# A change to a kernel

A Trainium2 kernel in raw Bass. Each change is traced through the code before it is run; then its result is given, and at the end why.

## The inputs

From the reference program:

~~~python
D_MODEL = 1024
BATCH = 1
SEQ = 256
DEPTH = 2
ATTN_HEADS = 8
ATTN_KV_HEADS = 2
ATTN_HEAD_DIM = D_MODEL // ATTN_HEADS
ATTN_WIDTH = ATTN_HEADS * ATTN_HEAD_DIM
ATTN_KV_WIDTH = ATTN_KV_HEADS * ATTN_HEAD_DIM
ATTN_ROT_DIM = ATTN_HEAD_DIM // 4
IDX_HEADS = 8
IDX_DIM = 64
IDX_ROT_DIM = IDX_DIM // 4
INDEX_TOPK = 256
Q_BLOCK = 128
ROPE_THETA = 500000.0
GDN_HEADS = 8
GDN_DK = 128
GDN_DV = 128
GDN_QK_WIDTH = GDN_HEADS * GDN_DK
GDN_WIDTH = GDN_HEADS * GDN_DV
GDN_QKV_WIDTH = 2 * GDN_QK_WIDTH + GDN_WIDTH
CONV_K = 4
CHUNK = 64
N_BRANCH = 2
NORM_EPS = 1e-6
IN_SPLITS = [
    ATTN_WIDTH,
    ATTN_KV_WIDTH,
    ATTN_KV_WIDTH,
    ATTN_WIDTH,
    IDX_HEADS * IDX_DIM,
    IDX_DIM,
    IDX_HEADS,
    GDN_QKV_WIDTH,
    GDN_WIDTH,
    GDN_HEADS,
    GDN_HEADS,
    N_BRANCH * D_MODEL,
]
IN_COLS = sum(IN_SPLITS)
IN_SPLIT_IDX = [sum(IN_SPLITS[:i + 1]) for i in range(len(IN_SPLITS) - 1)]
N_MIXERS = 4
HEADS_PER_GROUP = 4
NSA_HEADS = HEADS_PER_GROUP
def setup_inputs(seed=0):
    out = dict(first_inputs(seed))
    for name, value in second_inputs(seed + 1).items():
        if name != "x":
            out[name + "_2"] = value
    return out
def setup_inputs(seed=0):
    import zlib
    import numpy as np
    out = dict(_drawn_inputs(seed))
    spreads = {}
    factors = {'gdn_norm_gain': 2.714,
     'nsa_qk_gain_2': 4.113,
     'diff_qk_gain_2': 3.167,
     'gla_norm_2': 3.37,
     'hgrn_norm_2': 3.337,
     'ple_norm_2': 38.636,
     'diff_lambda_2': 4.219,
     'diff_norm_2': 5.619,
     'norm_ffn_2': 3.002}
    for name, (base, spread) in spreads.items():
        noise = np.random.default_rng([zlib.crc32(name.encode()), seed]).standard_normal(out[name].shape)
        drawn = base * np.exp(spread * noise) if base else spread * noise
        out[name] = __import__('jax').numpy.asarray(drawn.astype(out[name].dtype))
    for name, factor in factors.items():
        out[name] = (out[name] * factor).astype(out[name].dtype)
    return out
~~~

## The kernel

This version passes the check below. Parts that the changes do not touch are left out, as marked.

~~~python
import math
from contextlib import ExitStack
import numpy as np
import concourse.bass as bass
from concourse import mybir
P = 128
S = 256
T = S // P
D = 1024
KD = D // P
DEPTH = 2
F32 = mybir.dt.float32
# ... lines 13 to 26 left out
W_P1B = GATE0 - ZB0
HD = 64
(NQ0, KC0, KS0, VS0, KW0, VW0, NG0, DQ0, DK0, DV0, GQ0, GK0, GV0, GLR0, GOG0, RQ0, RF0, RI0, ROG0, COLS2) = (
    0, 256, 384, 448, 512, 576, 640, 652, 908, 1164, 1420, 1548, 1676, 1932, 1948, 2204, 2460, 2716, 2972, 3228)
NCMP, CMP_L, CMP_S = 15, 32, 16
FF = 3584
NE = 8
PLE = 256
LEVELS = 7
RING = 7
# ... lines 37 to 46 stand in the diff
    ctx = ExitStack()
    with ctx:
        sems = {}
        def sem(name):
            if name not in sems:
                sems[name] = ctx.enter_context(nc.semaphore(name))
            return sems[name]
        CHAINS = {
            "cmp_by_tensor": ("cmp_hT", "cmp_kv", "cmp_kT", "cmp_scores", "cmp_pT", "cmp_out"),
            "cmp_by_scalar": ("cmp_silu", "cmp_ksq", "cmp_kroot", "cmp_kT_out", "cmp_scaled", "cmp_exp", "cmp_pT_out"),
# ... lines 57 to 64 left out
        CHAINED = {name: (chain, i, len(names)) for chain, names in CHAINS.items() for i, name in enumerate(names)}
# ... lines 66 to 74 left out
        x_t = sb("x", T * D)
        X = x_t[:, :].rearrange("p (t d) -> p t d", t=T)
        ht_t = sb("hT", KD * S)
        HT = ht_t[:, :].rearrange("p (k s) -> p k s", k=KD)
        xn_t = sb("xn", T * D)
        XN = xn_t[:, :].rearrange("p (t d) -> p t d", t=T)
        mix_t = sb("mix", T * D)
        MIX = mix_t[:, :].rearrange("p (t d) -> p t d", t=T)
        ring = sb("ring", RING * HALF)
        ident_t = sb("ident", P)
        IDENT = ident_t[:, :]
# ... lines 86 to 109 left out
        GAINC = cols_t[:, 0:64]
        TAPS = cols_t[:, 64:256].rearrange("p (l k c) -> p l k c", l=DEPTH, k=CONV)
        rows_t = sb("param_rows", 2440)
        at = [0]
        def rows(n):
            at[0] += n
            return rows_t[:, at[0] - n:at[0]]
        R_GDN = rows(DEPTH * DK)
        R_KI = rows(DEPTH * IDX_D)
        R_DT = rows(DEPTH * GH)
        R_EA = rows(DEPTH * GH)
        R_NSA = rows(DEPTH * 4 * HD)
        R_DQK = rows(DEPTH * 2 * 32)
        R_LAM = rows(DEPTH * 4 * 32)
        R_DN = rows(DEPTH * HD)
        R_GLAN = rows(DEPTH * HD)
        R_HGN = rows(DEPTH * HD)
        CMPPOS = rows(DEPTH * CMP_L)
        GLAB = rows(DEPTH)
# ... lines 129 to 143 left out
        w2_t = sb("cmp_w2", DEPTH * 2 * 2 * HD)
        W2 = w2_t[:, :].rearrange("p (l j k n) -> p l j k n", l=DEPTH, j=2, k=2)
        router_t = sb("router", KD * NE)
        ROUTER = router_t[:, :].rearrange("p (k e) -> p k e", k=KD)
        AREA = 22720
        area = sb("area", AREA)
        def view(a, n):
            assert a + n <= AREA
            return area[:, a:a + n]
        psum = ctx.enter_context(nc.psum_tensor("psum", [P, 8, 512], F32))
        PS = psum[:, :, :]
# ... lines 155 to 171 left out
        WOVEN = ("p1", "zb", "gate")
        TILES, LOADS = [], []
        def half_view(n, shape):
            k, w = shape
            r = slot_of(n)
            return ring[:, r * HALF:r * HALF + k * w].rearrange("p (k w) -> p k w", k=k)
        def kview(w):
            return w.rearrange("(k p) n -> p k n", p=P)
        def tile(group, w, c0, n, evac, nk=KD):
            per = nk if nk * n <= HALF else nk // 2
            first = len(LOADS)
            for k in range(0, nk, per):
                LOADS.append(((per, n), [(None, kview(w)[:, k:k + per, c0:c0 + n])]))
            bank = 0 if group[0] in WOVEN else 2 * (len(TILES) % 2)
            TILES.append(dict(group=group, n=n, c0=c0, evac=evac, first=first, halves=nk // per, per=per, nk=nk,
                              end=len(LOADS), bank=bank))
        def span(group, w, c0, c1, evac, nk=KD):
# ... lines 189 to 192 left out
        for L in range(DEPTH):
            w = A["w_in"][L]
# ... lines 195 to 198 left out
            span(("gate", L), w, GATE0, COLS1, "act")
            span(("out", L), A["w_out"][L], 0, D, "dve")
        for L in range(DEPTH):
            span(("u", L), A["w_in_2"][L], 0, COLS2, "act")
            CMPW[L] = len(LOADS)
            for q in range(4):
                src = A["nsa_cmp_w1_2"][L].rearrange("j (l d) n -> j d l n", d=HD)
                LOADS.append(((8, 256), [(j, src[j, :, 8 * q:8 * q + 8, :]) for j in range(2)]))
            span(("out2", L), A["w_out_2"][L], 0, D, "dve")
            if L % 2 == 0:
                for c in range(0, FF, 512):
                    tile(("ffn", L), A["ffn_w_gate_2"][0], c, 512, "act")
                    tile(("ffn", L), A["ffn_w_up_2"][0], c, 512, "dve")
                DOWN[L] = len(LOADS)
                for k in range(0, FF // P, 2):
                    LOADS.append(((2, D), [(None, kview(A["ffn_w_down_2"][0])[:, k:k + 2, :])]))
            else:
                MOE0 = len(LOADS)
                MOE1 = MOE0 + NE * PER_EXPERT
                for _ in range(NE * PER_EXPERT):
                    LOADS.append(None)
            span(("pg", L), A["ple_w_gate_2"][L], 0, D, "act")
            span(("pp", L), A["ple_w_proj_2"][L], 0, D, "dve", PLE // P)
        def slot_of(n):
            return (n - MOE1 if n >= MOE1 else n - MOE0) % RING
        LANDED, counts = [], [0] * RING
        for n, load in enumerate(LOADS):
# ... lines 226 to 240 stand in the diff
            kind = TILES[g]["evac"]
            return "gemm_out_" + kind, sum(1 for d in TILES[:g + 1] if d["evac"] == kind)
        def acc(g):
            return PS[:, TILES[g]["bank"]:TILES[g]["bank"] + 2, :]
        def landed(eng, n):
            eng.wait_ge(sem(f"landed{slot_of(n)}"), LANDED[n])
        def used(n):
            return n + 1
        def gemm_begin(pe, g):
# ... lines 250 to 253 left out
        def gemm_steps(pe, gs, lhs, whole=None):
            for g in gs:
                d = TILES[g]
                gemm_begin(pe, g)
                for h in range(d["halves"]):
# ... lines 259 to 262 left out
                    w = half_view(n, (d["per"], d["n"]))
                    for k in range(d["per"]):
                        kk = h * d["per"] + k
# ... lines 266 to 268 left out
                        if (k + 1) % max(1, d["per"] // 4) == 0:
                            if k == d["per"] - 1:
                                last.then_inc(sem("weights_used"), 1)
# ... lines 272 to 275 left out
        def weave(main, other, n_main, n_other):
            done = 0
            for i in range(n_main):
                next(main)
                while (done + 1) * n_main <= (i + 1) * n_other:
                    next(other)
                    done += 1
            assert next(main, "end") == "end" and next(other, "end") == "end"
        def weave_tensor(main, other, n_main, n_other):
            done = 0
            for i in range(n_main):
                due = 4 * (i + 1) * n_other // n_main
                open_end = 4 * (i * n_other // n_main + 1)
                while next(main) == "gap":
# ... lines 290 to 292 left out
                while done < due:
                    next(other)
                    done += 1
            assert next(main, "end") == "end" and next(other, "end") == "end"
        def ht_lhs(k, t):
            return HT[:, k, t * P:(t + 1) * P]
        def transposes(blocks, bank0):
            for b, block in enumerate(blocks):
                for t in range(T):
                    src = block(t)
                    m = src.shape[1]
                    last = nc.tensor.transpose(PS[0:m, bank0 + b // 2, (b % 2) * S + t * P:(b % 2) * S + (t + 1) * P],
                                               src, IDENT)
            return last
        def bc(ap, shape):
            return ap.to_broadcast(shape)
# ... lines 309 to 318 left out
        def norm_dve(s, n, gain):
            s.eng.wait_ge(sem("norm_sums"), n + 1)
            s.after(nc.vector.tensor_scalar(MSQ, SS, 1.0 / D, EPS, ALU.mult, ALU.add).then_inc(sem("norm_means"), 1), "norm_means")
# ... lines 322 to 329 left out
            if gain is not None:
                for half in range(2):
                    s.eng.wait_ge(sem("norm_transposed"), told.get("ht_ready", 0) + 1)
                    ks = slice(4 * half, 4 * half + 4)
# ... lines 334 to 341 left out
        U = view(0, T * (QKV0)).rearrange("p (t c) -> p t c", t=T)
# ... lines 343 to 345 left out
        def proj1_pe(pe, L):
# ... lines 347 to 359 left out
            for i, g in enumerate(group("qkv", L)):
# ... lines 361 to 364 left out
                for j in range(4):
                    for k in range(KD):
# ... lines 367 to 373 left out
                        if j == 3 and k % 4 == 3:
                            last.then_inc(sem("weights_used"), 1)
# ... lines 376 to 381 left out
        def proj1_act(s, L):
# ... lines 383 to 394 left out
            for j, g in enumerate(group("qkv", L)):
                s.eng.wait_ge(sem("weights_used"), used(TILES[g]["end"] - 1))
                src = acc(g).rearrange("p b (j s) -> p (b j) s", j=2)
                s.after(nc.scalar.activation(XC[:, 4 * j:4 * j + 4, 3:3 + S], src, ACT.Copy).then_inc(sem("gemm_out_act"), 1), "gemm_out_act")
# ... lines 399 to 412 left out
            for g in group("ba", L):
                s.eng.wait_ge(sem("weights_used"), used(TILES[g]["end"] - 1))
# ... lines 415 to 418 left out
        SG = [xn_t[:, 1024 * i:1024 * i + 1024].rearrange("p (t c) -> p t c", t=T) for i in range(2)]
        def woven_act(s, names, L):
            for name in names:
                for i, g in enumerate(group(name, L)):
# ... lines 423 to 425 left out
                    s.eng.wait_ge(sem("weights_used"), used(d["end"] - 1))
                    a, b = d["c0"], d["c0"] + d["n"]
                    if name == "p1":
                        parts = [(U[:, :, max(a, lo):min(b, hi)], max(a, lo), min(b, hi), f) for lo, hi, f in
                                 ((0, Z0, ACT.Copy), (Z0, QI0, ACT.Silu), (QI0, QKV0, ACT.Copy))
                                 if max(a, lo) < min(b, hi)]
                    elif name == "zb":
                        parts = [(P1B[:, :, a - ZB0:b - ZB0], a, b, ACT.Silu)]
                    else:
                        if i >= 2:
                            s.eng.wait_ge(sem("gated"), 4 * L + i - 1)
                        parts = [(SG[i % 2], a, b, ACT.Sigmoid)]
                    for dst, lo, hi, f in parts[:-1]:
                        s.do(nc.scalar.activation(dst, acc(g)[:, :, lo - a:hi - a], f))
                    dst, lo, hi, f = parts[-1]
# ... lines 441 to 808 left out
        def attn_pe(pe, n, t, maps, values, outs):
# ... lines 810 to 823 left out
            per = 512 // w
# ... lines 825 to 906 left out
        def rope(s, v, half, f0, tmp):
# ... lines 908 to 912 left out
            for t in range(T):
                at, bt, ct, st, u, w = a[:, t], b[:, t], cos[:, t], sin[:, t], t1[:, t], t2[:, t]
# ... lines 915 to 1031 left out
        def mix_pe(pe, name, L, k):
            blocks = [(lambda t, j=j: MIX[:, t, j * P:(j + 1) * P]) for j in range(KD)]
            pe.wait_ge(sem("mix_ready"), 2 * k + 1)
            transposes(blocks[0:4], 4).then_inc(sem("mix_transposed"), 1)
            pe.wait_ge(sem("mix_ready"), 2 * k + 2)
# ... lines 1037 to 1040 left out
        def mix_act(s, k):
            for half in range(2):
                s.eng.wait_ge(sem("mix_transposed"), 2 * k + half + 1)
# ... lines 1044 to 1046 left out
        def residual_dve(s, name, L):
            gs = group(name, L)
            for i, g in enumerate(gs):
                d = TILES[g]
                s.eng.wait_ge(sem("weights_used"), used(d["end"] - 1))
# ... lines 1052 to 1054 left out
        def gate_dve(s):
            for half in range(2):
                c = slice(512 * half, 512 * half + 512)
                s.after(nc.vector.tensor_tensor(MIX[:, :, c], MIX[:, :, c], OA[:, :, c], ALU.add)
                        .then_inc(sem("mix_ready"), 1), "mix_ready")
# ... lines 1060 to 1084 left out
        def u_act(s, L):
            for g in group("u", L):
                d = TILES[g]
                s.eng.wait_ge(sem("weights_used"), used(d["end"] - 1))
# ... lines 1089 to 1119 left out
        def mixers_pe(pe, L, n0):
            yield
            pe.wait_ge(signal("cmp_x"), reached("cmp_x", L + 1))
            for q in range(4):
# ... lines 1124 to 1129 left out
                last.then_inc(sem("weights_used"), 1)
# ... lines 1131 to 1147 left out
            nc.tensor.transpose(PS[:, 6, 0:P], KCD.rearrange("p r d -> p (r d)"), IDENT).then_inc(signal("cmp_kT"), 1)
# ... lines 1149 to 1196 left out
        def mixers_act(s, L, n0):
            yield
            yield
            s.eng.wait_ge(sem("weights_used"), used(CMPW[L] + 3))
            s.after(nc.scalar.activation(HSB[0:32, :], PS[0:32, 4, 0:256], ACT.Silu).then_inc(signal("cmp_silu"), 1), "cmp_silu")
# ... lines 1202 to 1242 left out
        def prep_dve(s, L):
# ... lines 1244 to 1254 left out
            for i, (c, g) in enumerate(((KS0, 6), (KW0, 8))):
                src = bc(U2[:, :, c:c + HD].unsqueeze(2), [P, T, 2, HD])
# ... lines 1257 to 1388 left out
        def gla_pe(pe, L):
# ... lines 1390 to 1394 left out
            def out(u):
# ... lines 1396 to 1400 left out
                dst = PS[:, 3, (4 * t + h) * HD:(4 * t + h + 1) * HD]
# ... lines 1402 to 1522 left out
        def post_dve(s, L):
# ... lines 1524 to 1528 left out
            for t in range(T):
# ... lines 1530 to 1535 left out
                else:
                    s.after(ins.then_inc(sem("mix_ready"), 1), "mix_ready")
            s.do(nc.vector.tensor_tensor(MIX[:, :, 512:768], MIX[:, :, 512:768], U2[:, :, GOG0:GOG0 + 256], ALU.mult))
            s.after(nc.vector.tensor_tensor(MIX[:, :, 768:D], MIX[:, :, 768:D], U2[:, :, ROG0:ROG0 + 256], ALU.mult).then_inc(sem("mix_ready"), 1), "mix_ready")
# ... lines 1540 to 1542 left out
        def ffn_pe(pe, L):
            gs = group("ffn", L)
            def turn(f):
                pe.wait_ge(sem("gemm_out_dve"), evacuated(gs[2 * f + 1])[1])
                if f >= 2:
                    pe.wait_ge(sem("ffn_HT"), f - 1)
                transposes([(lambda t, j=j: HTOK[f % 2][:, t, j * P:(j + 1) * P]) for j in range(4)], 4 + 2 * (f % 2))\
                    .then_inc(sem("ffn_T"), 1)
            for f in range(7):
                gemm(pe, gs[2 * f], ht_lhs)
                gemm(pe, gs[2 * f + 1], ht_lhs)
                if f:
                    turn(f - 1)
            turn(6)
            pe.wait_ge(sem("ffn_HT"), 7)
            for i in range(14):
                n = DOWN[L] + i
                landed(pe, n)
                w = half_view(n, (2, D))
# ... lines 1562 to 1567 left out
                last.then_inc(sem("weights_used"), 1)
        def ffn_act(s, L):
# ... lines 1570 to 1575 left out
            for f in range(7):
                s.eng.wait_ge(sem("weights_used"), used(TILES[gs[2 * f]]["end"] - 1))
                if f >= 2:
                    s.eng.wait_ge(sem("gemm_out_dve"), evacuated(gs[2 * f - 3])[1])
                s.after(nc.scalar.activation(SGF[f % 2], acc(gs[2 * f]), ACT.Silu).then_inc(sem("gemm_out_act"), 1), "gemm_out_act")
# ... lines 1581 to 1584 left out
        def ffn_dve(s, L):
            gs = group("ffn", L)
            for f in range(7):
                g = gs[2 * f + 1]
                s.eng.wait_ge(sem("weights_used"), used(TILES[g]["end"] - 1))
# ... lines 1590 to 1593 left out
            s.eng.wait_ge(sem("weights_used"), used(DOWN[L] + 13))
# ... lines 1595 to 1597 left out
        SGP = view(12464, T * D).rearrange("p (t c) -> p t c", t=T)
        TMP = view(14512, T * 512).rearrange("p (t c) -> p t c", t=T)
        def ple_pe(pe, L, whole):
            pe.wait_ge(sem("ple_loaded"), 16 * (L + 1))
            transposes([(lambda t, j=j: PP[:, t, j * P:(j + 1) * P]) for j in range(2)], 4).then_inc(sem("ple_T"), 1)
            for i, g in enumerate(group("pg", L)):
# ... lines 1604 to 1607 left out
        def ple_act(s, L):
            s.eng.wait_ge(sem("ple_T"), L + 1)
            s.after(nc.scalar.activation(PPT, PS[:, 4, :].rearrange("p (k s) -> p k s", k=2), ACT.Copy).then_inc(sem("ple_pT"), 1), "ple_pT")
            for g in group("pg", L):
                d = TILES[g]
                s.eng.wait_ge(sem("weights_used"), used(d["end"] - 1))
                s.after(nc.scalar.activation(SGP[:, :, d["c0"]:d["c0"] + 512], acc(g), ACT.Sigmoid).then_inc(sem("gemm_out_act"), 1), "gemm_out_act")
        def ple_dve(s, L):
            s.eng.wait_ge(sem("gemm_out_act"), evacuated(group("pg", L)[-1])[1])
            for g in group("pp", L):
                d = TILES[g]
                c = slice(d["c0"], d["c0"] + 512)
                s.eng.wait_ge(sem("weights_used"), used(d["end"] - 1))
                s.after(nc.vector.tensor_tensor(TMP, SGP[:, :, c], acc(g), ALU.mult).then_inc(sem("gemm_out_dve"), 1), "gemm_out_dve")
                s.do(nc.vector.tensor_tensor(X[:, :, c], X[:, :, c], TMP, ALU.add))
            s.after(nc.vector.tensor_copy(SS[:, 0:1], SS[:, 0:1]).then_inc(sem("x_updated"), 1), "x_updated")
        PALL = view(0, T * (NE + 1) * CAP).rearrange("p (t e s) -> p t e s", t=T, e=NE + 1)
        WSEL = view(1728, T * NE * CAP).rearrange("p (t e s) -> p t e s", t=T, e=NE)
        PWT = view(3264, NE * S).rearrange("p (e s) -> p e s", e=NE)
# ... lines 1627 to 1637 stand in the diff
        MASK, EXPL, COMB, SLOT = [view(ROUTE + 96 + 16 * i, 16).rearrange("p (t e) -> p t e", t=T) for i in range(4)]
# ... lines 1639 to 1680 stand in the diff
            for t in range(T):
                for k in range(KD):
                    last = nc.tensor.matmul(PS[:, 4, t * NE:(t + 1) * NE], ht_lhs(k, t), ROUTER[:, k, :],
                                            start=k == 0, stop=k == KD - 1)
            last.then_inc(sem("moe_logits"), 1)
            pe.wait_ge(sem("moe_mask"), 1)
            nc.tensor.matmul(PS[:, 5, 0:NE], SUPPER, MASK[:, 0, :], start=True, stop=True)
            nc.tensor.matmul(PS[:, 5, NE:2 * NE], ONES, MASK[:, 0, :], start=True, stop=False)
            nc.tensor.matmul(PS[:, 5, NE:2 * NE], SUPPER, MASK[:, 1, :], start=False, stop=True)
# ... lines 1690 to 1692 left out
        def route_dve(s):
            s.do(nc.vector.memset(view(ROUTE, 192), NONCAUSAL))
# ... lines 1695 to 1715 left out
        def pass_dve(s, r):
            if r:
                s.do(nc.vector.tensor_scalar(SLOT, SLOT, -float(CAP), None, ALU.add))
            s.do(nc.vector.memset(PALL[:, :, NE, :], 0.0))
            for t in range(T):
                s.do(nc.vector.tensor_tensor(PALL[:, t, 0:NE, :], bc(IOTA.unsqueeze(1), [P, NE, CAP]),
                                             bc(SLOT[:, t].unsqueeze(2), [P, NE, CAP]), ALU.is_equal))
                ins = nc.vector.tensor_tensor(WSEL[:, t], PALL[:, t, 0:NE, :], bc(COMB[:, t].unsqueeze(2), [P, NE, CAP]),
# ... lines 1724 to 1726 left out
            ins.then_inc(ms("placed"), 1)
            nc.vector.memset(PWE, 0.0).then_inc(ms("PWE"), 1)
            nc.vector.memset(YT, 0.0).then_inc(ms("YT"), 1)
            for b in range(BLOCKS):
                nc.vector.memset(YE[:, b, :], 0.0).then_inc(ms("YE"), 1)
            s.eng.wait_ge(ms("YE"), 3 + r * PASS["YE"])
        def pass_pe(pe, r):
            def gather(e):
                for k in range(KD):
                    for t in range(T):
                        last = nc.tensor.matmul(PS[:, 6 + k // 4, (k % 4) * CAP:(k % 4 + 1) * CAP],
# ... lines 1738 to 1795 stand in the diff
            gather(0)
            for e in range(NE):
                for t in range(T):
                    c = ((e % 2) * T + t) * P
                    last = nc.tensor.transpose(PS[0:CAP, 2 + e // 2, c:c + P], WSEL[:, t, e, :], IDENT)
# ... lines 1801 to 1837 stand in the diff
        def pass_act(act, r):
            act.wait_ge(ms("placedT"), 1 + r * PASS["placedT"])
            nc.scalar.activation(PWT[0:CAP], PS[0:CAP, 2:6, :].rearrange("p b c -> p (b c)")
# ... lines 1841 to 1856 stand in the diff
                                         ACT.Copy).then_inc(ms("HT"), 1)
                act.wait_ge(ms("YT"), e + 1 + r * PASS["YT"])
                for b in range(BLOCKS):
                    if b < 2:
                        act.wait_ge(ms("down"), 2 * e + (b + 1) + r * PASS["down"])
                    else:
                        expert_used(act, r, e, PER_EXPERT)
                    nc.scalar.activation(YE[:, b, :], PS[:, b, 0:256], ACT.Copy).then_inc(ms("YE"), 1)
# ... lines 1865 to 1888 stand in the diff
                    dve.wait_ge(ms("YE"), 3 * e + (b + 4 + r * PASS["YE"]))
                    for j in range(4):
                        ins = nc.vector.tensor_copy(YT[32 * b:32 * b + 32, 256 * j:256 * j + 256],
                                                    YE[32 * j:32 * j + 32, b, :])
                ins.then_inc(ms("YT"), 1)
            add(NE, 0)
            add(NE, 1)
# ... lines 1896 to 1908 stand in the diff
            count = eng.value_load(cnt_i[0:1, 0:1], min_val=0, max_val=S)
            with eng.If(count > CAP):
                body()
        PSTAGE = view(0, 3 * P).rearrange("p (a c) -> p a c", a=3)
        LBT = [view(512 + 16 * i, 4) for i in range(4)]
        def rows_of(a):
            return a.rearrange("a b -> (a b)") if len(a.shape) == 2 else a.rearrange("a b c -> (a b c)")
        PARAMS = [(R_GDN, A["gdn_norm_gain"]), (R_KI, A["idx_k_gain"]), (R_DT, A["dt_bias"]), (R_EA, A["a_log"]),
                  (R_NSA, A["nsa_qk_gain_2"]), (R_DQK, A["diff_qk_gain_2"]), (R_LAM, A["diff_lambda_2"]),
                  (R_DN, A["diff_norm_2"]), (R_GLAN, A["gla_norm_2"]), (R_HGN, A["hgrn_norm_2"])]
        def load_cols(eng):
            for i, name in enumerate(("norm_gain", "norm_attn_2", "norm_ffn_2", "ple_norm_2")):
                eng.dma_start(PSTAGE[16 * i:16 * i + 16, 0, :], A[name].rearrange("l (k p) -> (l k) p", p=P))\
                    .then_inc(sem("col_params"), 16)
            for L in range(DEPTH):
                eng.dma_start(PSTAGE[0:96, 1 + L, :], A["conv_w"][L].rearrange("k (c p) -> (k c) p", p=P))\
                    .then_inc(sem("col_params"), 16)
        OTHERS = [(pos_t[:, :], A["positions"].rearrange("b (t p) -> p (b t)", p=P))]
        OTHERS += [(dst, rows_of(src).partition_broadcast(P)) for dst, src in PARAMS]
        for L in range(DEPTH):
            OTHERS.append((WG2[0:16, L * P:(L + 1) * P], A["gla_w_gate2_2"][L]))
            OTHERS.append((GLAB[:, L:L + 1], A["gla_b_gate_2"][L:L + 1, :].rearrange("a p -> p a")))
            for j in range(2):
                OTHERS.append((CMPPOS[64 * j:64 * j + 64, L * CMP_L:(L + 1) * CMP_L],
                               A["nsa_cmp_pos_2"][L, j].rearrange("l d -> d l")))
                OTHERS.append((W2[:, L, j], A["nsa_cmp_w2_2"][L, j].rearrange("(k p) n -> p k n", p=P)))
            OTHERS.append((LBC[:, L:L + 5:4], A["hgrn_lb_logits_2"][L].rearrange("(i p) -> p i", p=P)))
        OTHERS.append((ROUTER, kview(A["moe_router_2"][0])))
        def load_params(eng, a, b):
            for dst, src in OTHERS[a:b]:
                eng.dma_start(dst, src, allow_slow_non_contiguous=True).then_inc(sem("params"), 16)
        N_COLS, N_PARAMS = 4 + DEPTH, len(OTHERS)
        assert N_PARAMS <= 32
        def setup_pool(s):
            g = nc.gpsimd
            def triangle(dst, fill_where_not, base, step, cm, op=ALU.is_ge):
                s.do(g.affine_select(out=dst, in_=dst, compare_op=op, fill=fill_where_not, base=base,
                                     pattern=step, channel_multiplier=cm))
            s.do(g.memset(IDENT, 0.0))
            s.after(g.affine_select(out=IDENT, in_=IDENT, compare_op=ALU.not_equal, fill=1.0, base=0,
# ... lines 1949 to 1957 left out
            for dst, base, step, cm in ((UPPER, 0, 1, -1), (SUPPER, -1, 1, -1)):
                s.do(g.memset(dst, 1.0))
                triangle(dst, 0.0, base, [[step, P]], cm)
            for dst, value, base, step, cm in ((UBIAS, NEG, 0, 1, -1), (SLOWER, -NEG, -1, -1, 1)):
                s.do(g.memset(dst, 0.0))
                triangle(dst, value, base, [[step, P]], cm)
            for r in (slice(0, 64), slice(64, 128)):
                s.do(g.tensor_copy(IDENT2[r], IDENT[r, r]))
            wide_low = view(1024, P)
            for l in range(LEVELS):
# ... lines 1968 to 1976 left out
                for dst, lo, hi in ((wide_low, n, 2 * n - 1), (MT[:, l, :], 0, n - 1)):
                    triangle(dst, 0.0, -lo, pat, 1)
                    triangle(dst, 0.0, hi, neg, -1)
                if l < LEVELS - 1:
                    for r in (slice(0, 64), slice(64, 128)):
                        s.do(g.tensor_copy(MS[r, l, :], wide_low[r, r]))
            s.do(g.tensor_copy(MT[:, LEVELS, :], IDENT))
# ... lines 1984 to 1992 left out
        def setup_pe(pe):
            pe.wait_ge(sem("ident_ready"), 1)
            pe.wait_ge(sem("col_params"), 16 * N_COLS)
            nc.tensor.transpose(PS[:, 0, 0:64], PSTAGE[0:64, 0, :], IDENT[0:64, 0:64])
            for L in range(DEPTH):
                last = nc.tensor.transpose(PS[:, 0, 64 + 96 * L:160 + 96 * L], PSTAGE[0:96, 1 + L, :],
                                           IDENT[0:96, 0:96])
# ... lines 2000 to 2003 left out
        def setup_dve(s):
            s.eng.wait_ge(sem("params"), 16 * N_PARAMS)
            s.eng.wait_ge(sem("consts_ready"), 1)
            for L in range(DEPTH):
# ... lines 2008 to 2014 left out
                row = slice(L * HD, (L + 1) * HD)
# ... lines 2016 to 2029 left out
        def setup_act(s):
            s.eng.wait_ge(sem("params"), 16 * N_PARAMS)
            s.do(nc.scalar.activation(R_EA, R_EA, ACT.Exp))
            for L in range(DEPTH):
                s.eng.wait_ge(sem("lam_sum"), L + 1)
                s.after(nc.scalar.activation(LAMS, LAMS, ACT.Exp).then_inc(sem("lam_exp"), 1), "lam_exp")
            s.eng.wait_ge(sem("lb_shifted"), 1)
            s.do(nc.scalar.activation(LBT[1][:, 0:2], LBT[1][:, 0:2], ACT.Exp))
            s.after(nc.scalar.activation(LBT[2][:, 0:2], LBT[2][:, 0:2], ACT.Exp).then_inc(sem("lb_exp"), 1), "lb_exp")
        RFINAL = view(0, D)
        block = ctx.enter_context(nc.Block())
        @block.sync
        def _(sp):
            sp.dma_start(X, A["x"].rearrange("b (t p) d -> p (b t) d", p=P)).then_inc(sem("x_loaded"), 16)
# ... lines 2044 to 2053 stand in the diff
                shape, parts = load
                if n >= RING:
                    sp.wait_ge(sem("weights_used"), freed_before(n))
                for j, src in parts:
                    dst = half_view(n, shape)
                    if j is not None:
                        dst = dst[64 * j:64 * j + 64]
                    sp.dma_start(dst, src).then_inc(sem(f"landed{slot_of(n)}"), 16)
            sp.wait_ge(sem("out_ready"), 1)
            sp.dma_start(out.rearrange("b (t p) d -> p (b t) d", p=P), X).then_inc(sem("out_written"), 16)
            sp.wait_ge(sem("out_written"), 16)
        @block.gpsimd
        def _(pool):
            s = Steps(pool, "pool")
            setup_pool(s)
            for L in range(DEPTH):
# ... lines 2070 to 2075 left out
            pool.dma_start(RFINAL, A["final_gain"].partition_broadcast(P)).then_inc(sem("final_gain"), 16)
            s.fence()
            for L in range(DEPTH):
# ... lines 2079 to 2082 left out
                pool.dma_start(PP, A["p_2"][L].rearrange("b (t p) c -> p (b t) c", p=P))\
                    .then_inc(sem("ple_loaded"), 16)
                s.fence()
            pool.wait_ge(sem("ple_loaded"), 16 * DEPTH)
        @block.scalar
        def _(act):
            s = Steps(act, "act")
            n = at_n = 0
            for L in range(DEPTH):
# ... lines 2092 to 2097 left out
                weave(dsa_act(s, L, at_n), woven_act(s, ["zb", "gate"], L), DSA_STEPS, halves(["zb", "gate"], L))
# ... lines 2099 to 2105 left out
            for L in range(DEPTH):
# ... lines 2107 to 2114 left out
                mix_act(s, DEPTH + L)
# ... lines 2116 to 2131 left out
        def _(dve):
# ... lines 2133 to 2151 left out
            s.after(nc.vector.tensor_tensor(X, XN, bc(RFINAL.unsqueeze(1), [P, T, D]), ALU.mult).then_inc(sem("x_updated"), 1), "x_updated")
# ... lines 2153 to 2257 left out
~~~

## The check

Each version is built for the chip and then run in the instruction-level simulator with its race detector on. The run must end, and the outputs must be finite and agree with the reference within bounds. A version can fail by a data race, a semaphore race, a deadlock, NaN or inf, wrong values, a read of memory that it has not written, or a refusal by the build. The simulator fills memory that was never written with NaN and refuses most reads of bytes that still belong to an earlier tile.

## Change 1, to the kernel above

~~~diff
--- before.py
+++ after.py
@@ -37,10 +37,9 @@
 HALF = 2048
 PIECE = 448
 GROUP = 2 * PIECE
-MOE_RING = 8
+MOE_RING = 12
 MOE_SLOT = 4 * PIECE
-DOWN_SLOTS = 16
-PER_EXPERT = 4 * 8 + DOWN_SLOTS
+PER_EXPERT = 32 + 16
 CAP = 96
 BLOCKS = CAP // 32
 def blocks_kernel(nc, A, out):
@@ -226,15 +225,17 @@
             if load:
                 counts[slot_of(n)] += 16 * len(load[1])
             LANDED.append(counts[slot_of(n)])
-        assert PER_EXPERT % MOE_RING == 0 and RING * HALF == MOE_RING * MOE_SLOT
+        assert PER_EXPERT % MOE_RING == 0
+        def place(n):
+            if not MOE0 <= n < MOE1:
+                return slot_of(n) * HALF, HALF
+            return (n - MOE0) % MOE_RING * MOE_SLOT, MOE_SLOT
         def freed_before(n):
-            if MOE0 <= n < MOE0 + MOE_RING:
-                return MOE0 - RING + ((n - MOE0 + 1) * MOE_SLOT - 1) // HALF + 1
-            if MOE1 <= n < MOE1 + RING:
-                return MOE1 - MOE_RING + ((n - MOE1 + 1) * HALF - 1) // MOE_SLOT + 1
-            if MOE0 <= n < MOE1:
-                return n - MOE_RING + 1
-            return n - RING + 1
+            a, w = place(n)
+            m = n - 1
+            while m >= 0 and not (place(m)[0] < a + w and a < sum(place(m))):
+                m -= 1
+            return m + 1
         def group(name, L):
             return [g for g, d in enumerate(TILES) if d["group"] == (name, L)]
         def evacuated(g):
@@ -1627,11 +1628,10 @@
         PWE = view(5312, S)
         XG = view(5568, KD * CAP).rearrange("p (k s) -> p k s", k=KD)
         HET = view(6336, 7 * BLOCKS * P).rearrange("p (c b s) -> p c b s", c=7, b=BLOCKS)
-        SGE = view(9024, BLOCKS * PIECE).rearrange("p (b n) -> p b n", b=BLOCKS)
-        HE = view(10368, BLOCKS * GROUP).rearrange("p (b n) -> p b n", b=BLOCKS)
-        YE = view(13056, BLOCKS * 256).rearrange("p (b n) -> p b n", b=BLOCKS)
-        YT = view(13824, D)
-        ROUTE = 14848
+        HE = view(9024, BLOCKS * GROUP).rearrange("p (b n) -> p b n", b=BLOCKS)
+        YE = view(11712, BLOCKS * 256).rearrange("p (b n) -> p b n", b=BLOCKS)
+        YT = view(12480, D)
+        ROUTE = 13504
         LOGX = view(ROUTE, T * 16).rearrange("p (t e) -> p t e", t=T)
         LW = view(ROUTE + 32, T * 16).rearrange("p (t e) -> p t e", t=T)
         RPL, TOP = [view(ROUTE + 64 + 16 * i, 16).rearrange("p (t e) -> p t e", t=T) for i in range(2)]
@@ -1639,42 +1639,33 @@
         ESUM, CNT = view(ROUTE + 160, 2), view(ROUTE + 162, 1)
         cnt_i = sb("busiest_expert", 1, I32)
         IOTA = iota_t[:, 0:CAP]
-        def expert_slot(j, a, n):
-            c = (j % MOE_RING) * MOE_SLOT + a
-            return ring[:, c:c + n]
-        def expert_parts(e, j):
+        MORE = AREA - (MOE_RING - RING * HALF // MOE_SLOT) * MOE_SLOT
+        def expert_slot(j, a, n, step=1):
+            c = place(MOE0 + j)[0] + a
+            if c < RING * HALF:
+                return ring[:, c:c + n:step]
+            c += MORE - RING * HALF
+            return area[:, c:c + n:step]
+        def expert_part(e, j):
             if j < 32:
-                q, k = divmod(j, 8)
-                v = A[("moe_w_gate_2", "moe_w_up_2")[q % 2]].rearrange("x e (k p) (j n) -> p (x e k) j n", p=P, j=4)
-                c = PIECE * (q // 2)
-                return [(expert_slot(j, 0, MOE_SLOT).rearrange("p (a j n) -> p a j n", a=1, j=4),
-                         v[:, bass.ds(e * KD + k, 1), :, c:c + PIECE])]
-            v = A["moe_w_down_2"].rearrange("x e (k p) n -> p (x e k) n", p=P)
-            parts, at, end = [], 7 * (j - 32), 7 * (j - 32) + 7
-            while at < end:
-                upto = min(end, at // 4 * 4 + 4)
-                n = 256 * (upto - at)
-                parts.append((expert_slot(j, 256 * (at - 7 * (j - 32)), n).rearrange("p (a n) -> p a n", a=1),
-                              v[:, bass.ds(e * (FF // P) + down_chunk(at // 4), 1), 256 * (at % 4):256 * (at % 4) + n]))
-                at = upto
-            return parts
-        def down_chunk(i):
-            return 7 * (i % 4) + i // 4
-        PER_SLOT = [sum(16 * len(expert_parts(0, j)) for j in range(i, PER_EXPERT, MOE_RING)) for i in range(MOE_RING)]
+                q, k, half = j // 16, j % 16 // 2, j % 2 if j > 1 else 1 - j
+                v = A[("moe_w_gate_2", "moe_w_up_2")[q]].rearrange("x e (k p) n -> p (x e k) n", p=P)
+                return (expert_slot(j, 0, MOE_SLOT).rearrange("p (a n) -> p a n", a=1),
+                        v[:, bass.ds(e * KD + k, 1), MOE_SLOT * half:MOE_SLOT * half + MOE_SLOT])
+            v = A["moe_w_down_2"].rearrange("x e (p i) n -> p (x e) (i n)", p=P)
+            c = MOE_SLOT * (j - 32)
+            return expert_slot(j, 0, MOE_SLOT).rearrange("p (a n) -> p a n", a=1), v[:, bass.ds(e, 1), c:c + MOE_SLOT]
         def expert_landed(eng, r, e, j):
-            i = j % MOE_RING
-            upto = sum(16 * len(expert_parts(0, a)) for a in range(i, j + 1, MOE_RING))
-            if r == 0:
-                eng.wait_ge(sem(f"moe_landed{i}"), e * PER_SLOT[i] + upto)
-            else:
-                eng.wait_ge(sem(f"o_landed{i}"), e * PER_SLOT[i] + (upto + (r - 1) * NE * PER_SLOT[i]))
+            per = PER_EXPERT // MOE_RING
+            eng.wait_ge(sem(f"moe_landed{j % MOE_RING}"), e * (16 * per) + 16 * (j // MOE_RING + 1 + r * NE * per))
         def expert_used(eng, r, e, j):
             if r == 0:
                 eng.wait_ge(sem("weights_used"), e * PER_EXPERT + (MOE0 + j))
             else:
                 eng.wait_ge(sem("o_used"), e * PER_EXPERT + (j + (r - 1) * NE * PER_EXPERT))
-        PASS = dict(placed=1, placedT=1, PWT=1, PWE=NE + 1, YE=3 * NE + 3, YT=NE + 1, gather=NE + 1, XG=NE + 1,
-                    scatter=2 * NE + 2, added=2 * NE + 2, sg=2 * NE, h=2 * NE, T=7 * NE, HT=7 * NE, down=2 * NE)
+        PASS = dict(placed=1, placedT=1, PWT=1, PWE=NE + 1, YE=3 * NE + 3, YT=NE + 1, gather=2 * NE + 2, XG=2 * NE + 2,
+                    scatter=2 * NE + 2, added=2 * NE + 2, sg=2 * NE, h=2 * NE,
+                    T=7 * NE, HT=7 * NE, down=2 * NE)
         def ms(name):
             return sem("moe_" + name)
         def route_pe(pe):
@@ -1738,58 +1729,67 @@
                                                 XN[:, t, k * P:(k + 1) * P],
                                                 PALL[:, t, bass.ds(e, 1), :].rearrange("p a s -> p (a s)"),
                                                 start=t == 0, stop=t == 1)
-                last.then_inc(ms("gather"), 1)
+                    if k % 4 == 3:
+                        last.then_inc(ms("gather"), 1)
             def scatter(t):
                 for dh in range(2):
                     last = nc.tensor.matmul(PS[:, 6 + dh, :], PWE[0:CAP, t * P:(t + 1) * P],
                                             YT[0:CAP, 512 * dh:512 * dh + 512], start=True, stop=True)
                 last.then_inc(ms("scatter"), 1)
-            def piece(e, q):
-                for k in range(KD):
-                    expert_landed(pe, r, e, 8 * q + k)
-                    for b in range(BLOCKS):
-                        if q == 0 and k == 0:
-                            pe.wait_ge(ms("YE"), 3 * e + (b + 1 + r * PASS["YE"]))
-                        for j in range(4):
-                            last = nc.tensor.matmul(PS[32 * j:32 * j + 32, 3 * (q % 2) + b, 0:PIECE],
-                                                    XG[:, k, 32 * b:32 * b + 32],
-                                                    expert_slot(8 * q + k, PIECE * j, PIECE),
-                                                    start=k == 0, stop=k == KD - 1)
-                    last.then_inc(sem(("weights_used", "o_used", "o_used")[r]), 1)
+            def wide(e, q, k0, k1):
+                for k in range(k0, k1):
+                    for i, p in enumerate((1, 0) if (q, k) == (0, 0) else (0, 1)):
+                        slot = 16 * q + 2 * k + i
+                        expert_landed(pe, r, e, slot)
+                        if (q, k) == (1, 0):
+                            pe.wait_ge(ms("sg"), 2 * e + (p + 1) + r * PASS["sg"])
+                        for b in range(BLOCKS):
+                            if (q, k, p) == (0, 0, 0):
+                                pe.wait_ge(ms("YE"), 3 * e + (b + 1 + r * PASS["YE"]))
+                            for j in range(4):
+                                last = nc.tensor.matmul(PS[32 * j:32 * j + 32, 3 * p + b, 0:PIECE],
+                                                        XG[:, k, 32 * b:32 * b + 32],
+                                                        expert_slot(slot, j, MOE_SLOT - j, 4),
+                                                        start=k == 0, stop=k == KD - 1)
+                        last.then_inc(sem(("weights_used", "o_used", "o_used")[r]), 1)
             def turn(e, c):
-                pe.wait_ge(ms("h"), 2 * e + (1 if c < 3 else 2) + r * PASS["h"])
-                if c >= 2:
+                if c == 0:
+                    pe.wait_ge(ms("h"), 2 * e + 2 + r * PASS["h"])
+                if c < 2:
+                    pe.wait_ge(ms("XG"), 2 * e + (c + 3 + r * PASS["XG"]))
+                else:
                     pe.wait_ge(ms("HT"), 7 * e + (c - 1) + r * PASS["HT"])
                 for b in range(BLOCKS):
-                    last = nc.tensor.transpose(PS[:, 6 + c % 2, b * P:(b + 1) * P], HE[:, b, c * P:(c + 1) * P], IDENT)
+                    last = nc.tensor.transpose(PS[:, 6 + c % 2, b * P:(b + 1) * P], HE[:, b, c::7], IDENT)
                 last.then_inc(ms("T"), 1)
             def down_matmul(i, b, jj):
                 flat = 4 * i + jj
-                return nc.tensor.matmul(PS[32 * jj:32 * jj + 32, b, 0:256],
+                last = nc.tensor.matmul(PS[32 * jj:32 * jj + 32, b, 0:256],
                                         HET[:, i // 4, b, 32 * (i % 4):32 * (i % 4) + 32],
                                         expert_slot(32 + flat // 7, 256 * (flat % 7), 256),
                                         start=i == 0, stop=i == 27)
+                if b == 2 and flat % 7 == 6:
+                    last.then_inc(sem(("weights_used", "o_used", "o_used")[r]), 1)
+                return last
+            def down_landed(e, i):
+                for flat in range(4 * i, 4 * i + 4):
+                    if flat % 7 == 0:
+                        expert_landed(pe, r, e, 32 + flat // 7)
             def down(e, c):
                 pe.wait_ge(ms("HT"), 7 * e + (c + 1) + r * PASS["HT"])
                 for i in range(4 * c, 4 * c + 4):
-                    for jj in range(4):
-                        if i == jj == 0 or (4 * i + jj) % 7 == 0:
-                            expert_landed(pe, r, e, 32 + (4 * i + jj) // 7)
+                    down_landed(e, i)
                     for b in range(BLOCKS):
                         for jj in range(4):
-                            last = down_matmul(i, b, jj)
-                    if (4 * i + 4) // 7 > 4 * i // 7:
-                        last.then_inc(sem(("weights_used", "o_used", "o_used")[r]), 1)
+                            down_matmul(i, b, jj)
             def down_last(e):
                 pe.wait_ge(ms("HT"), 7 * e + 7 + r * PASS["HT"])
-                for q in (14, 15):
-                    expert_landed(pe, r, e, 32 + q)
+                for i in range(24, 28):
+                    down_landed(e, i)
                 for b in range(BLOCKS):
                     for i in range(24, 28):
                         for jj in range(4):
                             last = down_matmul(i, b, jj)
-                            if b == 2 and (i, jj) in ((24, 1), (26, 0), (27, 3)):
-                                last.then_inc(sem(("weights_used", "o_used", "o_used")[r]), 1)
                     if b < 2:
                         last.then_inc(ms("down"), 1)
             pe.wait_ge(ms("placed"), 1 + r * PASS["placed"])
@@ -1801,37 +1801,35 @@
             last.then_inc(ms("placedT"), 1)
             pe.wait_ge(ms("PWT"), 1 + r * PASS["PWT"])
             with pe.Fori(0, NE) as e:
-                pe.wait_ge(ms("XG"), e + 1 + r * PASS["XG"])
-                piece(e, 0)
+                pe.wait_ge(ms("XG"), 2 * e + (2 + r * PASS["XG"]))
+                wide(e, 0, 0, 3)
                 pe.wait_ge(ms("PWE"), e + 1 + r * PASS["PWE"])
                 pe.wait_ge(ms("YT"), e + 1 + r * PASS["YT"])
                 scatter(0)
-                piece(e, 1)
+                wide(e, 0, 3, 6)
                 pe.wait_ge(ms("added"), 2 * e + 1 + r * PASS["added"])
                 scatter(1)
-                pe.wait_ge(ms("sg"), 2 * e + 1 + r * PASS["sg"])
-                piece(e, 2)
+                wide(e, 0, 6, 8)
+                wide(e, 1, 0, 8)
                 pe.wait_ge(ms("added"), 2 * e + 2 + r * PASS["added"])
-                for c in range(3):
-                    turn(e, c)
-                piece(e, 3)
-                pe.wait_ge(ms("sg"), 2 * e + 2 + r * PASS["sg"])
+                gather(e + 1)
+                turn(e, 0)
+                turn(e, 1)
                 down(e, 0)
+                turn(e, 2)
                 turn(e, 3)
+                down(e, 1)
                 turn(e, 4)
-                down(e, 1)
                 turn(e, 5)
+                down(e, 2)
                 turn(e, 6)
-                down(e, 2)
-                pe.wait_ge(ms("HT"), 7 * e + 7 + r * PASS["HT"])
-                gather(e + 1)
                 down(e, 3)
                 down(e, 4)
                 down(e, 5)
                 down_last(e)
             pe.wait_ge(ms("PWE"), NE + 1 + r * PASS["PWE"])
             pe.wait_ge(ms("YT"), NE + 1 + r * PASS["YT"])
-            pe.wait_ge(ms("XG"), NE + 1 + r * PASS["XG"])
+            pe.wait_ge(ms("XG"), 2 * NE + 2 + r * PASS["XG"])
             scatter(0)
             pe.wait_ge(ms("added"), 2 * NE + 1 + r * PASS["added"])
             scatter(1)
@@ -1841,16 +1839,13 @@
                                  .rearrange("p (e s) -> p e s", e=NE), ACT.Copy).then_inc(ms("PWT"), 1)
             act.wait_ge(ms("PWT"), 1 + r * PASS["PWT"])
             with act.Fori(0, NE) as e:
-                def gate(p):
-                    expert_used(act, r, e, 16 * p + 8)
-                    if p:
-                        act.wait_ge(ms("h"), 2 * e + 1 + r * PASS["h"])
-                    nc.scalar.activation(SGE, PS[:, 0:3, 0:PIECE], ACT.Silu).then_inc(ms("sg"), 1)
-                gate(0)
+                for p in range(2):
+                    expert_used(act, r, e, 15 + p)
+                    nc.scalar.activation(HE[:, :, PIECE * p:PIECE * p + PIECE], PS[:, 3 * p:3 * p + 3, 0:PIECE], ACT.Silu)\
+                        .then_inc(ms("sg"), 1)
                 act.wait_ge(ms("scatter"), 2 * e + 2 + r * PASS["scatter"])
                 nc.scalar.activation(PWE[0:CAP], PWT[0:CAP, bass.ds(e, 1), :].rearrange("p a s -> p (a s)"), ACT.Copy)\
                     .then_inc(ms("PWE"), 1)
-                gate(1)
                 for c in range(7):
                     act.wait_ge(ms("T"), 7 * e + (c + 1) + r * PASS["T"])
                     nc.scalar.activation(HET[:, c], PS[:, 6 + c % 2, 0:BLOCKS * P].rearrange("p (b s) -> p b s", b=BLOCKS),
@@ -1865,24 +1860,25 @@
         def pass_loop_dve(s, r):
             dve = s.eng
             def evacuate(e):
-                dve.wait_ge(ms("gather"), e + (1 + r * PASS["gather"]))
-                nc.vector.tensor_tensor(XG.rearrange("p (b k) s -> p b k s", b=2),
-                                        PS[:, 6:8, 0:4 * CAP].rearrange("p b (k s) -> p b k s", k=4),
-                                        bc(GAINC[:, 40:48].rearrange("p (b k) -> p b k", b=2).unsqueeze(3),
-                                           [P, 2, 4, CAP]), ALU.mult).then_inc(ms("XG"), 1)
+                for half in range(2):
+                    dve.wait_ge(ms("gather"), 2 * e + (half + 1 + r * PASS["gather"]))
+                    ks = slice(4 * half, 4 * half + 4)
+                    nc.vector.tensor_tensor(XG[:, ks, :], PS[:, 6 + half, 0:4 * CAP].rearrange("p (k s) -> p k s", k=4),
+                                            bc(GAINC[:, 40 + 4 * half:44 + 4 * half].unsqueeze(2), [P, 4, CAP]), ALU.mult)\
+                        .then_inc(ms("XG"), 1)
             def add(e, t):
                 dve.wait_ge(ms("scatter"), 2 * e + (t + 1 + r * PASS["scatter"]))
                 nc.vector.tensor_tensor(X[:, t, :], X[:, t, :], banks(6, 2), ALU.add).then_inc(ms("added"), 1)
             def hidden(e, p):
-                expert_used(dve, r, e, 16 * p + 16)
+                expert_used(dve, r, e, 31 + p)
                 dve.wait_ge(ms("sg"), 2 * e + (p + 1) + r * PASS["sg"])
-                nc.vector.tensor_tensor(HE[:, :, PIECE * p:PIECE * p + PIECE], SGE, PS[:, 3:6, 0:PIECE], ALU.mult)\
-                    .then_inc(ms("h"), 1)
+                h = HE[:, :, PIECE * p:PIECE * p + PIECE]
+                nc.vector.tensor_tensor(h, h, PS[:, 3 * p:3 * p + 3, 0:PIECE], ALU.mult).then_inc(ms("h"), 1)
             evacuate(0)
             with dve.Fori(0, NE) as e:
                 add(e, 0)
+                add(e, 1)
                 hidden(e, 0)
-                add(e, 1)
                 hidden(e, 1)
                 evacuate(e + 1)
                 for b in range(BLOCKS):
@@ -1896,13 +1892,13 @@
             dve.wait_ge(ms("added"), 2 * NE + 2 + r * PASS["added"])
         def pass_loads(sp, r):
             with sp.Fori(0, NE) as e:
+                sp.wait_ge(ms("YE"), 3 * e + (3 + r * PASS["YE"]))
                 for j in range(PER_EXPERT):
-                    if j < MOE_RING:
-                        sp.wait_ge(ms("YE"), 3 * e + (3 + r * PASS["YE"]))
-                    else:
-                        sp.wait_ge(sem("o_used"), e * PER_EXPERT + (j - MOE_RING + 1 + (r - 1) * NE * PER_EXPERT))
-                    for dst, src in expert_parts(e, j):
-                        sp.dma_start(dst, src).then_inc(sem(f"o_landed{j % MOE_RING}"), 16)
+                    if j >= MOE_RING:
+                        n = freed_before(MOE0 + j) - MOE0 + (r - 1) * NE * PER_EXPERT
+                        sp.wait_ge(sem("o_used"), e * PER_EXPERT + n)
+                    dst, src = expert_part(e, j)
+                    sp.dma_start(dst, src).then_inc(sem(f"moe_landed{j % MOE_RING}"), 16)
             sp.wait_ge(ms("scatter"), 2 * NE + 2 + r * PASS["scatter"])
         def overflow(eng, body):
             eng.wait_ge(sem("moe_count"), 1)
@@ -2044,10 +2040,13 @@
             load_cols(sp)
             for n, load in enumerate(LOADS):
                 if load is None:
-                    sp.wait_ge(sem("weights_used"), freed_before(n))
+                    if freed_before(n):
+                        sp.wait_ge(sem("weights_used"), freed_before(n))
                     e, j = divmod(n - MOE0, PER_EXPERT)
-                    for dst, src in expert_parts(e, j):
-                        sp.dma_start(dst, src).then_inc(sem(f"moe_landed{j % MOE_RING}"), 16)
+                    if freed_before(n) == 0:
+                        sp.wait_ge(sem("mix_ready"), 4 * DEPTH)
+                    dst, src = expert_part(e, j)
+                    sp.dma_start(dst, src).then_inc(sem(f"moe_landed{j % MOE_RING}"), 16)
                     if n == MOE1 - 1:
                         overflow(sp, lambda: (pass_loads(sp, 1), pass_loads(sp, 2)))
                     continue
~~~

### Trace

1. Hunks in order.
- Constants: `MOE_RING` 8 to 12, `PER_EXPERT` still 48.
- `place` and `freed_before` replace the case list; they set the `weights_used` waits.
- Views: SGE is dropped; HE, YE, YT and ROUTE move down in `area`.
- `expert_slot` puts slots 8 to 11 in `area`; `expert_part` gives one DMA per slot; `moe_landed` serves all passes; PASS has gather and XG at 18.
- `gather` increments per half.
- PE: `wide` replaces `piece`; `turn`, `down` and `down_last` change; the loop is reordered.
- ACT: gates write HE.
- DVE: evacuation by halves, both adds first, `hidden` in place.
- `pass_loads` and the sync queue get new waits, one on `mix_ready`.

2. Space. Slots 0 to 7 end at 8*1792 = 14336 = RING*HALF. MORE = 22720 - 7168 = 15552, so slot 11 ends at exactly 22720. HE is 9024..11712, YE ..12480, YT ..13504, ROUTE 13504..13696. HET ends at 6336+2688 = 9024. SGP and TMP end at 15536, below 15552. Nothing printed overlaps.

3. Does `freed_before` name the right load? For n = MOE0, place is [0,1792); n-7 is the half in slot 0, so the wait is MOE0-6. For j = 7, [12544,14336) meets half slot 6, m = MOE0-1, wait MOE0. For j = 12, m = n-12, wait n-11. For MOE1, [0,2048) meets MoE slots 0 and 1 of the last round; the later is MOE1-11, wait MOE1-10. For ordinary n the same half is n-7, giving n-6 as before. PE consumes in index order (steps 5 and 7), so the counts are sound.

4. Slots 8 to 11, first trip. The scan reaches -1, giving 0, and the queue waits `mix_ready` 4*DEPTH = 8. `mix_pe` shows two increments per k, k = 0..3, so 8 is the last of layer 1. In `post_dve` that increment sits on the last multiply, which reads U2, after an `s.do` on the other part. Is a mixer reader of this `area` still running? The mixers feed MIX, which this increment follows. The definitions of PP and some mixer views are left out; no printed line shows a later use above 15552. Deadlock is not possible here: j = 7 already waited for the out2 tiles, which need the same mixing.

5. `wide`, slots 0..31. `expert_part`: j = 0 gives half 1, j = 1 half 0, later j half j%2. `wide` at (0,0) takes p = 1 then 0, so slot 0 is p = 1 and slot 1 is p = 0; afterwards i = p. At j = 16 both give half 0. The moving operand `expert_slot(slot, j, MOE_SLOT - j, 4)` has 448 elements for j = 0..3, equal to PIECE. Row group j, column m holds hidden unit 1792p+4m+j.

6. Does the layout survive to the down product? HE column u = 448p+m, unit 4u+j. `HE[:, b, c::7]` has 896/7 = 128 columns, u = c+7v, unit 28v+4c+j. With i = 4c+j that is row 28v+i, matching `"x e (p i) n -> p (x e) (i n)"`. Slot 32+flat//7 at 256*(flat%7) is column 256*flat of (i n), that is row part i, column block jj. Values agree.

7. Counts of use. `wide` gives 32 increments. `down` 0..5 covers flats 0..95, with 6, 13, ..., 90: 13. `down_last` has 97, 104, 111 in the b == 2 round: 3. The total is 48. In `down`, b = 2 comes after b = 0 and 1, and the Trainium skill states that matmuls complete in program order, so each release covers all its readers. Landing waits: flat 91 is in i = 22; 98 and 105 are in `down_last`.

8. Gates and banks. ACT waits 15+p: slot 14 is the last p = 0 use (15) and slot 15 the last p = 1 use (16). While it reads banks 0-2, PE writes only 3-5. `wide` q = 1 waits `sg` 2e+1 for p = 0 and 2e+2 for p = 1 before overwriting. `hidden` waits 31 and 32. `turn(e, 0)` waits `h` 2e+2, so `down` in banks 0-2 follows both reads. On the next expert p = 1 starts first in banks 3-5, already read; p = 0 waits YE 3e+b+1 per bank (e = 1: 4, 5, 6 after three memsets). This replaces the old guard at q = k = 0.

9. HE in place: ACT overwrites HE for e+1 only after 15 uses by PE, which follow all transposes of e. With SGE gone, the removed ACT wait on `h` guarded SGE alone. The DVE product reads HE and one PSUM operand, which is legal.

10. Banks 6 and 7. Scatter(0) follows XG 2e+2 and, from the prior expert, HT 7 in `down_last`. Scatter(1) waits added 2e+1. Gather waits added 2e+2. Turn 0 waits XG 2e+3, turn 1 waits 2e+4: the two evacuations of e+1 (`evacuate(0)` gave 2). Turn c >= 2 waits HT 7e+c-1, the evacuation of c-2. Evacuating bank 6 while bank 7 is gathered uses different banks.

11. XG: `evacuate(e+1)` waits for gather(e+1), issued after all of `wide`, so its readers are done. At the last trip gather(8) reads the zero column `PALL[:, :, NE, :]`; the totals are 18, as PASS says, and the final wait is 18.

12. Could the order hang? DVE does add 0, add 1, hidden 0; PE issues scatter(0), three k, scatter(1), two k, then q = 1, needing `sg` and its slots landed. ACT does both gates, then waits scatter 2e+2, already issued. PWE is rewritten after both scatters. Then T/HT: down(0) needs HT 1, turn 2 needs HT 1, down_last HT 7. HET is rewritten only after turns that follow the old `down`. No cycle.

13. Landing counts: 48/12 = 4 per slot, 64 per expert; j = 47 on slot 11 at e = 7 waits 7*64+64 = 512, and r = 1 adds 512. A reload of a slot waits for `used`, which follows PE's landing wait, so increments do not mix. The Trainium skill warns against two in-flight DMAs sharing one semaphore; here each slot has one, and each slot one DMA.

14. `pass_loads`: for j < 12 one wait YE 3e+3 follows the last use of the prior expert, since ACT's b = 2 copy waits all 48. For j = 12, freed_before - MOE0 = 1, so `o_used` e*48+1+(r-1)*384. All agree, and pass_loads ends on the last scatter before `pg` loads follow.

15. The counts, layout, banks and releases close. The riskiest new access is the early DMA into `area` from 15552, closed by `sp.wait_ge(sem("mix_ready"), 4 * DEPTH)` as far as printed lines go; left-out views are the remaining doubt. The forecast is a pass.

Verdict before the run: it passes the check (chance of passing: 82 in 100).

### Result

The version passed the check. It also gave the right result on a Trainium2 chip.

## Why change 1 passed

A near version failed with a data race:

~~~text
RaceCondition: Single-core race (core 0)
WRITE(area) without proper synchronization with prior op READ(area) which is PE instruction #4523, but this WRITE is only synchronized with PE instructions through #4522.
Prior Instruction I-11986 :  PE Matmult wait:S[moe_h]>=R[PE_tmp_11711] out=[dt.float32@psum_set+3072:[[4096, 128], [1, 128]]] in=[dt.float32@ident_set:[[128, 128], [1, 128]], dt.float32@area_set+9024:[[22720, 128], [7, 128]]] start_tensor_calc=True stop_tensor_calc=True is_transpose=True tile_size=(128, 128) tile_position=(0, 0) 
[cut]
~~~

From that version to this one (the hunks that bear on the fault; 8 others are left out):

~~~diff
--- before.py
+++ after.py
@@ -1753,6 +1754,9 @@
                         last.then_inc(sem(("weights_used", "o_used", "o_used")[r]), 1)
             def turn(e, c):
-                pe.wait_ge(ms("h"), 2 * e + (1 if c < 3 else 2) + r * PASS["h"])
-                if c >= 2:
+                if c == 0:
+                    pe.wait_ge(ms("h"), 2 * e + 2 + r * PASS["h"])
+                if c < 2:
+                    pe.wait_ge(ms("XG"), 2 * e + (c + 3 + r * PASS["XG"]))
+                else:
                     pe.wait_ge(ms("HT"), 7 * e + (c - 1) + r * PASS["HT"])
                 for b in range(BLOCKS):
~~~

The place most easily broken is the first transpose of HE. `turn` reads `HE[:, b, c::7]`: 128 columns from c to c+889, so even c = 0 spans both halves, 0..447 and 448..895, which `hidden(e, 0)` and `hidden(e, 1)` write. The line that asks for both halves directly is `pe.wait_ge(ms("h"), 2 * e + 2 + r * PASS["h"])` at c == 0; that turn's `XG` wait, for an evacuation that DVE issues after `hidden(e, 1)`, orders it as well. Later turns follow in PE program order.

The near version waited `2 * e + (1 if c < 3 else 2)`, so turn 0 could start after the first half only. The message shows a transpose waiting on `moe_h`, reading `area_set+9024` with step 7 into `psum_set+3072`, bank 6: turn c = 0, b = 0. The writer is cut. Likely it is `hidden(e, 1)`, whose wait `expert_used(dve, r, e, 31 + p)` gives 32 and so reaches only the last `wide` matmul, likely #4522.

The kernel before the change used the same 1-or-2 wait safely: its turns read `c * P:(c + 1) * P`, and turns 0 to 2 end at column 384, inside the first 448. The deciding rule comes from the code and the message: a reader must be ordered after every writer whose values it is meant to read.

The trace in hindsight. Step 8 quotes the deciding wait, "`turn(e, 0)` waits `h` 2e+2", but uses it only for banks 0-2. Step 6 gives the column set c+7v, yet no step joins the two to say that turn 0 reads both halves of HE.

Step 2 is false in "Nothing printed overlaps": SGP is 12464..14512 and covers YT, 12480..13504; that sharing rests on the order of phases, not on addresses.

Step 4 rested on left-out lines for views above 15552; the pass leaves no race there in the simulator's run.

To carry over. When a read of a buffer filled in halves changes from contiguous blocks to a stride, recount which halves each read spans, and check that the semaphore value waited for covers the last writer of every one.
